# Sharing the low-part weight split between the Pool and Vector engines in the pair loops and at the layer change, with first-half projection units and transposes interleaved on the Tensor engine

A Trainium2 kernel in raw Bass, reviewed for correctness before it was run.

## The reference

~~~python
import jax, jax.numpy as jnp
from jax import lax
import numpy as np
D_MODEL = 1024
BATCH = 1
SEQ = 512
DEPTH = 2
CHUNK = 64
HEAD_DIM = 64
ROT_DIM = HEAD_DIM // 4
ROPE_THETA = 500000.0
RMS_EPS = 1e-6
LN_EPS = 1e-6
NEG_INF = -1e30
FOX_HEADS = 8
FOX_WIDTH = FOX_HEADS * HEAD_DIM
FOX_BLOCK = 128
DSA_HEADS = 8
DSA_WIDTH = DSA_HEADS * HEAD_DIM
IDX_HEADS = 8
IDX_DIM = 64
DSA_TOPK = 256
DSA_BLOCK = 64
FOX_SPLITS = (FOX_WIDTH, FOX_WIDTH, FOX_WIDTH, FOX_HEADS, FOX_WIDTH)
DSA_SPLITS = (DSA_WIDTH, DSA_WIDTH, DSA_WIDTH, IDX_HEADS * IDX_DIM, IDX_DIM, IDX_HEADS, DSA_WIDTH)
IN0_DIM = sum(FOX_SPLITS) + sum(DSA_SPLITS)
MIX0_WIDTH = FOX_WIDTH + DSA_WIDTH
CHK_HEADS = 16
CHK_WIDTH = CHK_HEADS * HEAD_DIM
CHK_LEFT_CHUNKS = 8
MAX_REL_DIST = 128
CHK_SPLITS = (CHK_WIDTH, CHK_WIDTH, CHK_WIDTH, CHK_WIDTH)
IN1_DIM = sum(CHK_SPLITS)
kernel_name = "hybrid_fox_dsa_chunkattn_sandwich"
def rms_norm(x, g):
    xf = x.astype(jnp.float32)
    y = xf * lax.rsqrt(jnp.mean(xf * xf, axis=-1, keepdims=True) + RMS_EPS)
    return (y * g.astype(jnp.float32)).astype(x.dtype)
def layer_norm(x, g, b):
    xf = x.astype(jnp.float32)
    mu = jnp.mean(xf, axis=-1, keepdims=True)
    xc = xf - mu
    y = xc * lax.rsqrt(jnp.mean(xc * xc, axis=-1, keepdims=True) + LN_EPS)
    return (y * g.astype(jnp.float32) + b.astype(jnp.float32)).astype(x.dtype)
def take_cols(h, sizes):
    out, off = [], 0
    for n in sizes:
        out.append(h[..., off:off + n])
        off += n
    return out
def to_heads(t, n_heads):
    return t.reshape(t.shape[0], t.shape[1], n_heads, HEAD_DIM)
def rope_tables(positions):
    inv_freq = ROPE_THETA ** (-jnp.arange(0, ROT_DIM, 2, dtype=jnp.float32) / ROT_DIM)
    ang = positions.astype(jnp.float32)[..., None] * inv_freq
    return jnp.cos(ang), jnp.sin(ang)
def apply_partial_rope(t, cos, sin):
    half = ROT_DIM // 2
    c = cos[:, :, None, :].astype(t.dtype)
    s = sin[:, :, None, :].astype(t.dtype)
    t1, t2, tp = t[..., :half], t[..., half:ROT_DIM], t[..., ROT_DIM:]
    return jnp.concatenate([t1 * c - t2 * s, t2 * c + t1 * s, tp], axis=-1)
def forgetting_attention(q, k, v, f_logit):
    B, S, H, D = q.shape
    F = jnp.cumsum(jax.nn.log_sigmoid(f_logit.astype(jnp.float32)), axis=1)
    Fh = F.transpose(0, 2, 1)
    scale = D ** -0.5
    key_pos = jnp.arange(S)
    def block(i):
        start = i * FOX_BLOCK
        qb = lax.dynamic_slice_in_dim(q, start, FOX_BLOCK, axis=1)
        Fq = lax.dynamic_slice_in_dim(Fh, start, FOX_BLOCK, axis=2)
        s = jnp.einsum('bqhd,bkhd->bhqk', qb, k, preferred_element_type=jnp.float32) * scale
        s = s + Fq[..., None] - Fh[:, :, None, :]
        q_pos = start + jnp.arange(FOX_BLOCK)
        causal = key_pos[None, :] <= q_pos[:, None]
        s = jnp.where(causal[None, None], s, NEG_INF)
        p = jax.nn.softmax(s, axis=-1)
        return jnp.einsum('bhqk,bkhd->bqhd', p.astype(v.dtype), v)
    out = lax.map(block, jnp.arange(S // FOX_BLOCK))
    return out.transpose(1, 0, 2, 3, 4).reshape(B, S, H * D)
def dsa_attention(q, k, v, iq, ik, iw, top_k):
    B, S, H, D = q.shape
    scale = D ** -0.5
    idx_scale = (IDX_HEADS * IDX_DIM) ** -0.5
    key_pos = jnp.arange(S)
    def block(i):
        start = i * DSA_BLOCK
        qb = lax.dynamic_slice_in_dim(q, start, DSA_BLOCK, axis=1)
        iqb = lax.dynamic_slice_in_dim(iq, start, DSA_BLOCK, axis=1)
        iwb = lax.dynamic_slice_in_dim(iw, start, DSA_BLOCK, axis=1)
        q_pos = start + jnp.arange(DSA_BLOCK)
        limit = (q_pos // CHUNK + 1) * CHUNK
        admissible = key_pos[None, :] < limit[:, None]
        rel = jax.nn.relu(jnp.einsum('bqhd,bkd->bqhk', iqb, ik, preferred_element_type=jnp.float32))
        score = jnp.einsum('bqhk,bqh->bqk', rel, iwb.astype(jnp.float32)) * idx_scale
        score = jnp.where(admissible[None], score, NEG_INF)
        _, sel = lax.top_k(score, top_k)
        ksel = jax.vmap(lambda kb, ib: kb[ib])(k, sel)
        vsel = jax.vmap(lambda vb, ib: vb[ib])(v, sel)
        s = jnp.einsum('bqhd,bqkhd->bhqk', qb, ksel, preferred_element_type=jnp.float32) * scale
        ok = sel < limit[None, :, None]
        s = jnp.where(ok[:, None], s, NEG_INF)
        p = jax.nn.softmax(s, axis=-1)
        return jnp.einsum('bhqk,bqkhd->bqhd', p.astype(v.dtype), vsel)
    out = lax.map(block, jnp.arange(S // DSA_BLOCK))
    return out.transpose(1, 0, 2, 3, 4).reshape(B, S, H * D)
def chunk_band_attention(q, k, v, rel_table):
    B, S, H, D = q.shape
    scale = D ** -0.5
    left = CHK_LEFT_CHUNKS * CHUNK
    band = left + CHUNK
    kp = jnp.pad(k, ((0, 0), (left, 0), (0, 0), (0, 0)))
    vp = jnp.pad(v, ((0, 0), (left, 0), (0, 0), (0, 0)))
    i = jnp.arange(CHUNK)
    j = jnp.arange(band)
    dist = i[:, None] - j[None, :] + left
    bucket = jnp.clip(dist, -MAX_REL_DIST, MAX_REL_DIST) + MAX_REL_DIST
    bias = rel_table[:, bucket].astype(jnp.float32)
    def block(c):
        start = c * CHUNK
        qb = lax.dynamic_slice_in_dim(q, start, CHUNK, axis=1)
        kb = lax.dynamic_slice_in_dim(kp, start, band, axis=1)
        vb = lax.dynamic_slice_in_dim(vp, start, band, axis=1)
        s = jnp.einsum('bqhd,bkhd->bhqk', qb, kb, preferred_element_type=jnp.float32) * scale
        s = s + bias[None]
        valid = j >= left - start
        s = jnp.where(valid[None, None, None, :], s, NEG_INF)
        p = jax.nn.softmax(s, axis=-1)
        return jnp.einsum('bhqk,bkhd->bqhd', p.astype(vb.dtype), vb)
    out = lax.map(block, jnp.arange(S // CHUNK))
    return out.transpose(1, 0, 2, 3, 4).reshape(B, S, H * D)
def even_layer(x, cos, sin, pre_g, post_g, w_in, b_forget, idx_k_g, idx_k_b, w_out, top_k):
    B, S, _ = x.shape
    h = rms_norm(x, pre_g)
    proj = jnp.einsum('bsd,de->bse', h, w_in)
    fq, fk, fv, f_logit, f_gate, dq, dk, dv, iq, ik, iw, d_gate = take_cols(proj, FOX_SPLITS + DSA_SPLITS)
    fox = forgetting_attention(to_heads(fq, FOX_HEADS), to_heads(fk, FOX_HEADS),
                               to_heads(fv, FOX_HEADS), f_logit + b_forget)
    fox = fox * jax.nn.silu(f_gate)
    dq = apply_partial_rope(to_heads(dq, DSA_HEADS), cos, sin)
    dk = apply_partial_rope(to_heads(dk, DSA_HEADS), cos, sin)
    dv = to_heads(dv, DSA_HEADS)
    iq = apply_partial_rope(iq.reshape(B, S, IDX_HEADS, IDX_DIM), cos, sin)
    ik = apply_partial_rope(layer_norm(ik, idx_k_g, idx_k_b)[:, :, None, :], cos, sin)[:, :, 0, :]
    dsa = dsa_attention(dq, dk, dv, iq, ik, iw, top_k) * jax.nn.silu(d_gate)
    y = jnp.einsum('bse,ed->bsd', jnp.concatenate([fox, dsa], axis=-1), w_out)
    return x + rms_norm(y, post_g)
def odd_layer(x, pre_g, post_g, w_in, rel_table, w_out):
    h = rms_norm(x, pre_g)
    proj = jnp.einsum('bsd,de->bse', h, w_in)
    cq, ck, cv, c_gate = take_cols(proj, CHK_SPLITS)
    att = chunk_band_attention(to_heads(cq, CHK_HEADS), to_heads(ck, CHK_HEADS),
                               to_heads(cv, CHK_HEADS), rel_table)
    y = jnp.einsum('bse,ed->bsd', att * jax.nn.silu(c_gate), w_out)
    return x + rms_norm(y, post_g)
def setup_inputs(seed: int = 0) -> dict:
    key = jax.random.key(seed)
    ks = jax.random.split(key, 12)
    n_even = (DEPTH + 1) // 2
    n_odd = DEPTH // 2
    f32 = jnp.float32
    x = jax.random.normal(ks[0], (BATCH, SEQ, D_MODEL), f32)
    positions = jnp.broadcast_to(jnp.arange(SEQ, dtype=jnp.int32), (BATCH, SEQ))
    pre_norm_g = 1.0 + 0.05 * jax.random.normal(ks[1], (DEPTH, D_MODEL), f32)
    post_norm_g = 1.0 + 0.05 * jax.random.normal(ks[2], (DEPTH, D_MODEL), f32)
    w_in_even = jax.random.normal(ks[3], (n_even, D_MODEL, IN0_DIM), f32) * D_MODEL ** -0.5
    b_forget = jax.random.uniform(ks[4], (n_even, FOX_HEADS), f32, minval=1.0, maxval=5.0)
    idx_k_g = 1.0 + 0.05 * jax.random.normal(ks[5], (n_even, IDX_DIM), f32)
    idx_k_b = 0.02 * jax.random.normal(ks[6], (n_even, IDX_DIM), f32)
    w_out_even = jax.random.normal(ks[7], (n_even, MIX0_WIDTH, D_MODEL), f32) * MIX0_WIDTH ** -0.5
    w_in_odd = jax.random.normal(ks[8], (n_odd, D_MODEL, IN1_DIM), f32) * D_MODEL ** -0.5
    rel_bias = 0.5 * jax.random.normal(ks[9], (n_odd, CHK_HEADS, 2 * MAX_REL_DIST + 1), f32)
    w_out_odd = jax.random.normal(ks[10], (n_odd, CHK_WIDTH, D_MODEL), f32) * CHK_WIDTH ** -0.5
    return {"x": x, "positions": positions, "pre_norm_g": pre_norm_g, "post_norm_g": post_norm_g,
            "w_in_even": w_in_even, "b_forget": b_forget, "idx_k_g": idx_k_g, "idx_k_b": idx_k_b,
            "w_out_even": w_out_even, "w_in_odd": w_in_odd, "rel_bias": rel_bias, "w_out_odd": w_out_odd}
def reference(x, positions, pre_norm_g, post_norm_g, w_in_even, b_forget, idx_k_g, idx_k_b,
              w_out_even, w_in_odd, rel_bias, w_out_odd):
    seq = x.shape[1]
    top_k = min(DSA_TOPK, seq // 4)
    cos, sin = rope_tables(positions)
    for layer in range(DEPTH):
        if layer % 2 == 0:
            e = layer // 2
            x = even_layer(x, cos, sin, pre_norm_g[layer], post_norm_g[layer], w_in_even[e],
                           b_forget[e], idx_k_g[e], idx_k_b[e], w_out_even[e], top_k)
        else:
            o = layer // 2
            x = odd_layer(x, pre_norm_g[layer], post_norm_g[layer], w_in_odd[o], rel_bias[o], w_out_odd[o])
    return x
_drawn_inputs = setup_inputs
def setup_inputs(seed=0):
    import zlib
    import numpy as np
    out = dict(_drawn_inputs(seed))
    spreads = {}
    factors = {}
    for name, (base, spread) in spreads.items():
        noise = np.random.default_rng([zlib.crc32(name.encode()), seed]).standard_normal(out[name].shape)
        drawn = base * np.exp(spread * noise) if base else spread * noise
        out[name] = __import__('jax').numpy.asarray(drawn.astype(out[name].dtype))
    for name, factor in factors.items():
        out[name] = (out[name] * factor).astype(out[name].dtype)
    return out
~~~

## The kernel before

This version passed the check below.

Parts that the change does not touch are left out, as marked.

~~~python
from contextlib import ExitStack, contextmanager
import numpy as np
import concourse.bass as bass
from concourse import mybir
F32 = mybir.dt.float32
F32R = mybir.dt.float32r
BF16 = mybir.dt.bfloat16
I32 = mybir.dt.int32
ALU = mybir.AluOpType
ACT = mybir.ActivationFunctionType
AX = mybir.AxisListType
P = 128
D = 1024
S = 512
KT = D // P
NT = S // P
HD = 64
ROT = HD // 4
PAIRS = 8
FOX_PAIRS = 4
IDX_UNITS = 4
IDX_HEADS = 8
SMALL = 80
F_ROW, IW_ROW = 64, 72
TOPK = min(256, S // 4)
ROUNDS = TOPK // 8
CHUNK = 64
REL = 128
TAB = 2 * REL + 1
EXT = 640
THETA = 500000.0
EPS = 1e-6
NEG = -1e30
TAKEN = -3e38
BIG = 3e38
SCALE = HD ** -0.5
IDX_SCALE = (IDX_HEADS * HD) ** -0.5
OFF = [0, 128, 384, 768]
PACK = 1280
W_OFF = [None, 0, 256, 640]
W_PACK = 1152
KOFF = [0, 512, 896, 1152]
TWO_PI = 2 * np.pi
PI_HI = 6.28125
PI_MID = float(np.float32(0.0019350051879882812))
PI_LO = float(np.float32(TWO_PI - PI_HI - PI_MID))
PI_MAX = 3.1415925
ROUND_MAGIC = 12582912.0
SWAP = [i + 8 if i < 8 else i - 8 if i < 16 else i for i in range(32)]
GROUPS = [(0, [3]), (1, [3]), (0, [2]), (1, [2]), (0, [1, 0]), (1, [1, 0])]
class Steps:
# ... lines 52 to 62 left out
    def loop(self, count, per_turn):
        base, n = self.base, self.n
        with self.eng.Fori(0, count) as i:
            self.base, self.n = base + n + i * per_turn, 0
            yield i
# ... lines 68 to 72 left out
def alone(eng):
    eng.nop(nofuse=True)
def trunk_program(nc, x, positions, pre_g, post_g, w_units, w_small, b_forget, idx_g, idx_b,
                  rel_bias, rope_consts, out, neg_f_dram, ext_dram):
    with ExitStack() as ctx:
        def sb(name, shape, dt=F32):
            return ctx.enter_context(nc.sbuf_tensor(name, shape, dt))
        def sem(name):
            return ctx.enter_context(nc.semaphore(name))
        bank = [ctx.enter_context(nc.psum_tensor(f"bank{i}", [P, S], F32)) for i in range(8)]
# ... lines 83 to 92 left out
        mix_lo = sb("mix_lo", [P, PAIRS, S], F32R)
        w_raw = sb("w_raw", [P, 4, D])
        w_hi = sb("w_hi", [P, 4, D], F32R)
        w_lo = sb("w_lo", [P, 4, D], F32R)
        q_hi = sb("q_hi", [P, S], F32R)
        q_lo = sb("q_lo", [P, S], F32R)
# ... lines 99 to 178 left out
        x_added = sem("x_added")
        w_hi_ready = sem("w_hi_ready")
        w_lo_ready = sem("w_lo_ready")
        unit_used = sem("unit_used")
        ws_hi_ready = sem("ws_hi_ready")
# ... lines 184 to 233 left out
        def _(sp):
# ... lines 235 to 242 left out
            sp.dma_start(pos_i, positions.partition_broadcast(P)).then_inc(rope_landed, 16)
            sp.dma_start(w_raw[:, 0, :], w_units[0]).then_inc(raw_landed[0], 16)
            for half in range(2):
                for col, src in ((0, idx_g), (1, idx_b)):
# ... lines 247 to 249 left out
            for j in range(1, 4):
                sp.dma_start(w_raw[:, j, :], w_units[j]).then_inc(raw_landed[j], 16)
            def load_round(r, first):
                for j in range(4):
                    sp.wait_ge(w_lo_ready, 4 * (r - 1) + j + 1)
                    sp.dma_start(w_raw[:, j, :], w_units[first + j]).then_inc(raw_landed[j], 16)
            with sp.Fori(0, 10) as i:
                load_round(i + 1, 4 * i + 4)
            with sp.Fori(0, 12) as i:
                load_round(i + 11, 4 * i + 36)
            with sp.Fori(0, 2) as i:
                load_round(i + 23, 4 * i + 76)
            for t in range(NT):
                sp.wait_ge(x_added, NT + t + 1)
                sp.dma_start(out[t * P:(t + 1) * P, :], xt[:, t, :]).then_inc(out_stored, 16)
            sp.wait_ge(out_stored, 16 * NT)
        @block.gpsimd
        def _(pool):
            st = Steps(pool, pool_steps)
            pool.memset(half_neg[:, :], -0.5)
            pool.memset(sel_bias[:, 0:P], 0.0)
            pool.memset(ident[:, :], 0.0)
            pool.memset(causal_b[:, :], 0.0)
            st.done(pool.memset(chunk_b[:, :], 0.0))
            st.done(pool.affine_select(out=ident[:, :], in_=ident[:, :], compare_op=ALU.not_equal, fill=1.0,
                                       base=0, pattern=[[-1, P]], channel_multiplier=1))
            pool.affine_select(out=causal_b[:, :], in_=causal_b[:, :], compare_op=ALU.is_ge, fill=NEG,
                               base=0, pattern=[[-1, P]], channel_multiplier=1)
            pool.memset(chunk_b[0:CHUNK, CHUNK:P], NEG)
            pool.memset(sel_bias[0:CHUNK, CHUNK:P], NEG)
            pool.tensor_copy(ident_b[:, :], ident[:, :]).then_inc(consts_ready, 1)
            def x_rstd(layer, t):
                pool.wait_ge(sumsq_ready, NT * layer + t + 1)
                st.done(pool.tensor_scalar(mean_sq[:, layer, 0, t:t + 1], sum_sq[:, layer, 0, t, 0:1],
                                           1.0 / D, EPS, ALU.mult, ALU.add))
                pool.tensor_tensor(rstd[:, layer, 0, t:t + 1], mean_sq[:, layer, 0, t:t + 1],
                                   half_neg[:, 0:1], ALU.pow).then_inc(rstd_ready, 1)
            def y_rstd(layer, t):
                pool.wait_ge(ysq_ready, NT * layer + t + 1)
                both = sum_sq[:, layer, 1, t, :]
                st.done(pool.tensor_tensor(both[:, 0:1], both[:, 0:1], both[:, 1:2], ALU.add))
                st.done(pool.tensor_scalar(mean_sq[:, layer, 1, t:t + 1], both[:, 0:1],
                                           1.0 / D, EPS, ALU.mult, ALU.add))
                pool.tensor_tensor(rstd[:, layer, 1, t:t + 1], mean_sq[:, layer, 1, t:t + 1],
                                   half_neg[:, 0:1], ALU.pow).then_inc(yrstd_ready, 1)
            def normalise(g):
                for h in range(2):
                    pool.wait_ge(inv_ready, 2 * g + h + 1)
                    alone(pool)
                    for t in (3, 2, 1, 0):
                        seg = probs[:, h, OFF[t]:OFF[t] + (t + 1) * P]
                        pool.tensor_scalar(seg, seg, row_inv[:, 4 * h + t:4 * h + t + 1], 0.0,
                                           ALU.mult, ALU.add).then_inc(probs_ready, 1)
            def load_fox_bias(pair):
                src = neg_f_dram[pair].rearrange("(o n) -> o n", o=1).partition_broadcast(P)
                pool.dma_start(bias[:, :, :].rearrange("p h s -> p (h s)"), src).then_inc(bias_landed, 16)
            def load_chk_bias(pair):
                rows = ext_dram[pair].rearrange("(h n) -> h n", h=2)[:, P - 1:P - 1 + P * (EXT - 1)]
                src = rows.rearrange("h (p w) -> p h w", w=EXT - 1)[:, :, 0:S]
                pool.dma_start(bias[:, :, :], src).then_inc(bias_landed, 16)
            for t in range(NT):
                x_rstd(0, t)
            pool.wait_ge(normed_ready, NT)
            pool.dma_start(g_pre[:, :], pre_g[1:2, :].partition_broadcast(P)).then_inc(gpre_landed[1], 16)
            pool.wait_ge(ik_var_ready, 1)
            pool.tensor_tensor(ik_stat[:, 2, :], ik_stat[:, 1, :], half_neg[:, :], ALU.pow)\
                .then_inc(ik_rstd_ready, 1)
            pool.wait_ge(neg_f_ready, 1)
            pool.dma_start(neg_f_dram.rearrange("a (b s) -> (a b) s", b=2), small[F_ROW:F_ROW + 8, :])\
                .then_inc(neg_f_stored, 16)
            pool.wait_ge(neg_f_stored, 16)
            load_fox_bias(0)
            for r, j in ((1, 2), (1, 3), (2, 0), (2, 1)):
                pool.wait_ge(w_lo_ready, 4 * r + j)
                pool.wait_ge(w_hi_ready, 4 * r + j + 1)
                pool.tensor_tensor(w_lo[:, j, :], w_raw[:, j, :], w_hi[:, j, :].bitcast(F32), ALU.subtract)\
                    .then_inc(w_lo_ready, 1)
            pool.wait_ge(ext_ready, 1)
            pool.dma_start(ext_dram.rearrange("a (h p w) -> (a h) p w", h=2, p=P),
                           ext.rearrange("h (o w) -> h o w", o=1).to_broadcast([16, P, EXT]))\
                .then_inc(ext_stored, 16)
            with pool.Fori(0, 3) as g:
                normalise(g)
                pool.wait_ge(scored, 6 * g + 6)
                load_fox_bias(g + 1)
            with pool.Fori(3, 8) as g:
                normalise(g)
            pool.wait_ge(ext_stored, 16)
            pool.dma_start(g_post[:, :], post_g[0:1, :].partition_broadcast(P)).then_inc(gpost_landed, 16)
            pool.wait_ge(scored, 24)
            load_chk_bias(0)
            for t in range(2):
                y_rstd(0, t)
            for t in range(2):
                x_rstd(1, t)
            for t in range(2, NT):
                y_rstd(0, t)
            pool.wait_ge(y_read, NT)
            pool.dma_start(g_post[:, :], post_g[1:2, :].partition_broadcast(P)).then_inc(gpost_landed, 16)
            for t in range(2, NT):
                x_rstd(1, t)
            with pool.Fori(0, 7) as i:
                normalise(i + 8)
                pool.wait_ge(scored, 6 * i + 54)
                load_chk_bias(i + 1)
            normalise(15)
            for t in range(NT):
                y_rstd(1, t)
        @block.scalar
        def _(act):
            st = Steps(act, act_steps)
            def split_hi(r, j, first=False):
                act.wait_ge(raw_landed[j], 16 * r + 16)
                if not first:
                    act.wait_ge(unit_used, 4 * r + j - 3)
                act.activation(w_hi[:, j, :], w_raw[:, j, :], ACT.Copy).then_inc(w_hi_ready, 1)
            def x_square(layer, t):
                if layer == 0:
                    act.wait_ge(x_landed[t], 16)
                else:
                    act.wait_ge(x_added, t + 1)
                if layer or t:
                    act.wait_ge(sumsq_ready, NT * layer + t)
                if layer:
                    act.wait_ge(ysq_ready, 2 if t < 2 else 4)
                act.activation(squares[:, :], xt[:, t, :], ACT.Square,
                               accum_out=sum_sq[:, layer, 0, t, 0:1]).then_inc(sumsq_ready, 1)
            def h_high(layer, t):
                for half in range(2):
                    n = 2 * (NT * layer + t) + half
                    act.wait_ge(xt_ready, n + 1)
                    act.activation(h_hi[:, 4 * half:4 * half + 4, t * P:(t + 1) * P],
                                   tile_bank[t][half][:, :].rearrange("p (k s) -> p k s", k=4),
                                   ACT.Copy).then_inc(h_hi_ready, 1)
            def y_square(layer, t):
                if t % 2 == 0:
                    act.wait_ge(y_ready, 2 * layer + t // 2 + 1)
                else:
                    act.wait_ge(unit_used, 4 * ((9, 21)[layer] + t) + 4)
# ... lines 389 to 442 left out
            def project(a, r):
                split_hi(r + 1, 0)
                q_high(a, r, False, bank[0])
                split_hi(r + 1, 1)
                k_high(a, r, False, bank[1])
                v_stage(a, r)
                split_hi(r + 1, 2)
# ... lines 450 to 494 left out
            for j in range(4):
                split_hi(0, j, first=True)
            act.wait_ge(small_done, 1)
            act.activation(small, bank[0][0:SMALL, :], ACT.Copy).then_inc(small_ready, 1)
# ... lines 499 to 501 left out
            act.activation(fa, fa, ACT.Ln, bias=1.0).then_inc(fl_ready, 1)
            q_high(0, 0, False)
            act.wait_ge(angle_ready, 2)
            act.activation(sin_t[:, :], rope_b[:, :], ACT.Sin).then_inc(sine_ready, 1)
# ... lines 506 to 518 left out
            split_hi(1, 0)
            k_high(0, 0, False)
            split_hi(1, 1)
            idx_high(0, ik_hi)
# ... lines 523 to 538 left out
            body(0, 0, "fox")
            with act.Fori(1, 3) as g:
                body(g, g, "fox")
            with act.Fori(3, 7) as g:
                body(g, g, "dsa")
            last_body(7, 7, 9)
            def out_norms(layer, r, last):
                for j in (2, 3):
                    split_hi(r + 2, j)
                y_square(layer, 0)
                y_square(layer, 1)
                split_hi(r + 3, 0)
                if not last:
                    x_square(1, 0)
                split_hi(r + 3, 1)
                if not last:
                    x_square(1, 1)
                split_hi(r + 3, 2)
                split_hi(r + 3, 3)
                if not last:
                    h_high(1, 0)
                    h_high(1, 1)
                y_square(layer, 2)
                if not last:
                    split_hi(r + 4, 0)
                    split_hi(r + 4, 1)
                    split_hi(r + 4, 2)
                y_square(layer, 3)
                if not last:
                    x_square(1, 2)
                    split_hi(r + 4, 3)
                    x_square(1, 3)
                    h_high(1, 2)
                    h_high(1, 3)
            out_norms(0, 9, False)
            project(8, 13)
            with act.Fori(0, 7) as i:
                body(i + 8, i, "chk", 4)
            last_body(15, 7, 21)
            out_norms(1, 21, True)
        @block.vector
        def _(dve):
            st = Steps(dve, dve_steps)
            def split_lo(r, j):
                dve.wait_ge(w_hi_ready, 4 * r + j + 1)
                dve.tensor_tensor(w_lo[:, j, :], w_raw[:, j, :], w_hi[:, j, :].bitcast(F32), ALU.subtract)\
                    .then_inc(w_lo_ready, 1)
            def x_scale(layer, t):
                dve.wait_ge(rstd_ready, NT * layer + t + 1)
                if t == 0:
                    dve.wait_ge(gpre_landed[layer], 16)
                if layer and t >= 2:
                    dve.wait_ge(xt_ready, 2 * (NT * layer + t - 1))
                dve.scalar_tensor_tensor(out=normed[layer][t], in0=xt[:, t, :], scalar=rstd[:, layer, 0, t:t + 1],
                                         in1=g_pre[:, :], op0=ALU.mult, op1=ALU.mult).then_inc(normed_ready, 1)
            def h_low(layer, t):
                for half in range(2):
                    dve.wait_ge(h_hi_ready, 2 * (NT * layer + t) + half + 1)
                    ks = slice(4 * half, 4 * half + 4)
                    dve.tensor_tensor(h_lo[:, ks, t * P:(t + 1) * P],
                                      tile_bank[t][half][:, :].rearrange("p (k s) -> p k s", k=4),
                                      h_hi[:, ks, t * P:(t + 1) * P].bitcast(F32),
                                      ALU.subtract).then_inc(h_lo_ready, 1)
            def y_scale(layer, t):
                dve.wait_ge(yrstd_ready, NT * layer + t + 1)
                if t == 0:
                    dve.wait_ge(gpost_landed, 16 * (layer + 1))
                for half in range(2):
                    cols = slice(half * S, (half + 1) * S)
                    ins = dve.scalar_tensor_tensor(out=y_normed[:, t % 2, cols], in0=tile_bank[t][half][:, :],
                                                   scalar=rstd[:, layer, 1, t:t + 1], in1=g_post[:, cols],
                                                   op0=ALU.mult, op1=ALU.mult)
                ins.then_inc(y_read, 1)
                dve.wait_ge(y_read, NT * layer + t + 1)
                dve.tensor_tensor(xt[:, t, :], xt[:, t, :], y_normed[:, t % 2, :], ALU.add).then_inc(x_added, 1)
            def rope(src, scale, dst=rope_b):
                alone(dve)
                st.done(dve.stream_shuffle(rope_a[:, :], src, SWAP))
                a = st.mark(dve.scalar_tensor_tensor(out=rope_a[:, :], in0=rope_a[:, :], scalar=scale,
                                                     in1=sin_t[:, :], op0=ALU.mult, op1=ALU.mult))
# ... lines 619 to 622 left out
            def q_low(a, r, rotary, src=proj_bank[0]):
# ... lines 624 to 628 left out
                if rotary:
                    dve.tensor_tensor(q_lo[:, :], rope_b[:, :], q_hi[:, :].bitcast(F32), ALU.subtract)\
                        .then_inc(q_ready, 1)
                else:
                    dve.scalar_tensor_tensor(out=q_lo[:, :], in0=src[:, :], scalar=SCALE,
                                             in1=q_hi[:, :].bitcast(F32), op0=ALU.mult, op1=ALU.subtract)\
                        .then_inc(q_ready, 1)
            def k_low(a, r, rotary, src=proj_bank[1]):
                if rotary:
                    src = k_roped
                dve.wait_ge(k_hi_ready, a + 1)
                dve.tensor_tensor(k_lo[:, :], src[:, :], k_hi[:, :].bitcast(F32), ALU.subtract)\
                    .then_inc(k_ready, 1)
            def k_rope(a, r):
# ... lines 643 to 679 left out
                        st.wait(found[t - 1])
                        alone(dve)
                        last = st.mark(dve.match_replace(row, best8[:, t - 1, :], row, TAKEN))
                    st.wait(last)
                    alone(dve)
            def mix_pair(g):
                dve.wait_ge(pv_done, 2 * g + 2)
                wait_past(dve, mix_lo_ready, g)
                dve.wait_ge(gate_ready, g + 1)
                dve.scalar_tensor_tensor(out=mix[:, :], in0=pv_bank[:, :], scalar=0.5, in1=gate,
                                         op0=ALU.mult, op1=ALU.mult).then_inc(mixed, 1)
            def mix_low(g, pair):
                dve.wait_ge(mix_hi_ready, g + 1)
                dve.tensor_tensor(mix_lo[:, pair, :], mix[:, :], mix_hi[:, pair, :].bitcast(F32), ALU.subtract)\
                    .then_inc(mix_lo_ready, 1)
            def project(a, r):
                split_lo(r + 1, 0)
                q_low(a, r, False, bank[0])
                split_lo(r + 1, 1)
                k_low(a, r, False, bank[1])
                split_lo(r + 1, 2)
                gate_make(a)
                split_lo(r + 1, 3)
            def first_scores(g, kind):
                if kind == "fox":
                    dve.wait_ge(bias_landed, 16 * g + 16)
                if kind == "chk":
                    dve.wait_ge(bias_landed, 64 + 16 * (g - 8) + 16)
                wait_past(dve, pt_ready, 6 * g)
                score(g, 0, kind)
                score(g, 1, kind)
            def body(g, pair, kind, nxt, shift=0, rounds=(0, 0)):
                r = g + 2 + shift
                first_scores(g, kind)
                for n in range(2, 6):
                    score(g, n, kind)
                split_lo(r + 1, 0)
                inverse(g, 0)
                inverse(g, 1)
                q_low(g + 1, r, nxt == "dsa")
                if nxt == "dsa":
                    k_rope(g + 1, r)
                split_lo(r + 1, 1)
                k_low(g + 1, r, nxt == "dsa")
                search(rounds[0])
                split_lo(r + 1, 2)
                search(rounds[1])
                mix_pair(g)
                gate_make(g + 1)
                mix_low(g, pair)
                split_lo(r + 1, 3)
            def last_body(g, pair, kind, r):
                first_scores(g, kind)
                for n in range(2, 6):
                    score(g, n, kind)
                inverse(g, 0)
                inverse(g, 1)
                for j in range(4):
                    split_lo(r + 1, j)
                split_lo(r + 2, 0)
                mix_pair(g)
                mix_low(g, pair)
                split_lo(r + 2, 1)
            x_scale(0, 0)
            x_scale(0, 1)
            x_scale(0, 2)
            h_low(0, 0)
            x_scale(0, 3)
            h_low(0, 1)
            dve.wait_ge(ws_hi_ready, 1)
            dve.tensor_tensor(ws_lo[:, :, :], ws_raw, ws_hi[:, :, :].bitcast(F32), ALU.subtract)\
                .then_inc(ws_lo_ready, 1)
            h_low(0, 2)
            h_low(0, 3)
            split_lo(0, 0)
            split_lo(0, 1)
            dve.wait_ge(rope_landed, 32)
            st.done(dve.tensor_copy(angle, pos_i))
            st.done(dve.tensor_scalar(angle, angle, rope_c[:, 0:1], None, ALU.mult))
# ... lines 759 to 785 left out
            st.done(dve.tensor_scalar(stat[0], stat[0], 1.0 / HD, None, ALU.mult))
            st.done(dve.tensor_tensor(ik_c, ik, spread(0), ALU.subtract))
            st.done(dve.tensor_tensor(ik_sq, ik_c, ik_c, ALU.mult))
            st.done(dve.tensor_reduce(stat[1], ik_sq, AX.X, ALU.add))
            dve.tensor_scalar(stat[1], stat[1], 1.0 / HD, EPS, ALU.mult, ALU.add).then_inc(ik_var_ready, 1)
            q_low(0, 0, False)
            dve.wait_ge(ik_rstd_ready, 1)
            dve.tensor_tensor(ik_dup[:, :, 0, :], ik_c, spread(2), ALU.mult)
            dve.tensor_tensor(ik_dup[:, :, 1, :], ik_c, spread(2), ALU.mult).then_inc(ik_dup_ready, 1)
            split_lo(0, 2)
            dve.wait_ge(sine_ready, 2)
            dve.tensor_scalar(sin_t[:, :], sin_t[:, :], rope_c[:, 1:2], None, ALU.mult)
# ... lines 798 to 800 left out
            def idx_low(n, hi, lo):
                dve.wait_ge(i_roped, n + 1)
                dve.wait_ge(i_hi_ready, n + 1)
                dve.tensor_tensor(lo, roped_buf[n % 2][:, :], hi.bitcast(F32), ALU.subtract).then_inc(i_lo_ready, 1)
            def query_rope(j):
                dve.wait_ge(unit_used, j + 3)
# ... lines 807 to 817 left out
                    dve.wait_ge(relu_ready, s + 1)
                    if h == 0:
                        dve.tensor_scalar(row, relu[:, s % 2, 0:w], weight, None, ALU.mult).then_inc(relu_used, 1)
                    else:
                        dve.wait_ge(relu_used, s - 2)
                        dve.scalar_tensor_tensor(out=row, in0=relu[:, s % 2, 0:w], scalar=weight, in1=row,
                                                 op0=ALU.mult, op1=ALU.add).then_inc(relu_used, 1)
            dve.wait_ge(ik_t_ready, 1)
            st.done(dve.tensor_scalar(ik_gained, bank[2][:, :], ik_gb[:, 0:1], ik_gb[:, 1:2], ALU.mult, ALU.add))
            idx_rope(0, ik_gained)
            split_lo(0, 3)
            k_low(0, 0, False)
            idx_low(0, ik_hi, ik_lo)
            query_rope(0)
            split_lo(1, 0)
            query_low(0)
            index_steps(0, 6)
            split_lo(1, 1)
            query_rope(1)
            query_low(1)
            st.done(dve.memset(ones8, 1.0))
            dve.wait_ge(fl_ready, 1)
            st.done(dve.tensor_scalar(fz, fz, 0.0, None, ALU.min))
            st.done(dve.tensor_tensor(fz, fa, fz, ALU.subtract))
            dve.tensor_tensor_scan(small[rows, :], ones8, fz, 0.0, ALU.mult, ALU.add).then_inc(neg_f_ready, 1)
            dve.wait_ge(neg_f_ready, 1)
            index_steps(6, 12)
            query_rope(2)
            query_low(2)
            left = EXT - TAB
            dve.tensor_copy(ext[:, left:EXT], tab[:, ::-1])
            dve.tensor_copy(ext[:, 0:left], tab[:, TAB - 1:TAB].to_broadcast([16, left])).then_inc(ext_ready, 1)
            index_steps(12, 18)
            query_rope(3)
            query_low(3)
            index_steps(18, 24)
            dve.wait_ge(w_lo_ready, 10)
            split_lo(2, 2)
            dve.wait_ge(relu_used, 24)
            for t in (1, 2, 3):
                end = W_OFF[t] + (t + 1) * P
                last = st.mark(dve.memset(work[0:CHUNK, end - CHUNK:end], NEG))
            gate_make(0)
            split_lo(2, 3)
            st.wait(last)
            rounds = (3, 2)
            assert 3 * sum(rounds) + 1 == ROUNDS
            body(0, 0, "fox", "fox", rounds=rounds)
            with st.loop(2, 6 * sum(rounds)) as i:
                body(i + 1, i + 1, "fox", "fox", rounds=rounds)
            body(3, 3, "fox", "dsa", rounds=(1, 0))
            for t in (1, 2, 3):
                w = (t + 1) * P
                last = st.mark(dve.tensor_scalar(sel_bias[:, OFF[t]:OFF[t] + w], work[:, W_OFF[t]:W_OFF[t] + w],
                                                 TAKEN, NEG, ALU.not_equal, ALU.mult))
            st.wait(last)
            dve.wait_ge(consts_ready, 1)
            with st.loop(3, 6) as i:
                body(i + 4, i + 4, "dsa", "dsa")
            last_body(7, 7, "dsa", 9)
            def out_norms(layer, r, last):
                for j in (2, 3):
                    split_lo(r + 2, j)
                y_scale(layer, 0)
                y_scale(layer, 1)
                for j in range(4):
                    split_lo(r + 3, j)
                    if not last and j < 2:
                        x_scale(1, j)
                if not last:
                    h_low(1, 0)
                    h_low(1, 1)
                if not last:
                    split_lo(r + 4, 0)
                y_scale(layer, 2)
                if not last:
                    split_lo(r + 4, 1)
                y_scale(layer, 3)
                if not last:
                    x_scale(1, 2)
                    split_lo(r + 4, 2)
                    x_scale(1, 3)
                    split_lo(r + 4, 3)
                    h_low(1, 2)
                    h_low(1, 3)
            out_norms(0, 9, False)
            project(8, 13)
            with st.loop(7, 0) as i:
                body(i + 8, i, "chk", "chk", 4)
            last_body(15, 7, "chk", 21)
            out_norms(1, 21, True)
        @block.tensor
        def _(pe):
            def transpose_x(layer, t):
                pe.wait_ge(normed_ready, NT * layer + t + 1)
                if layer:
                    pe.wait_ge(y_read, t + 1)
                for half in range(2):
                    for k in range(4):
                        src = normed[layer][t][:, (4 * half + k) * P:(4 * half + k + 1) * P]
                        ins = pe.transpose(tile_bank[t][half][:, k * P:(k + 1) * P], src, ident[:, :])
                    ins.then_inc(xt_ready, 1)
            def three_passes(dst, a_hi, a_lo, b_hi, b_lo, start, stop):
                pe.matmul(dst, a_hi, b_hi, start=start, stop=False)
                pe.matmul(dst, a_hi, b_lo, start=False, stop=False)
                return pe.matmul(dst, a_lo, b_hi, start=False, stop=stop)
            def unit(r, j, dst, first=0, last=S):
                pe.wait_ge(w_lo_ready, 4 * r + j + 1)
                toks = slice(first, last)
                for k in range(KT):
                    cols = slice(k * P, (k + 1) * P)
                    ins = three_passes(dst[:, toks], w_hi[:, j, cols], w_lo[:, j, cols], h_hi[:, k, toks],
                                       h_lo[:, k, toks], k == 0, k == KT - 1)
                if last == S:
                    ins.then_inc(unit_used, 1)
            def unit_q(a, r):
                wait_past(pe, v_staged, a)
                unit(r, 0, proj_bank[0])
            def unit_k(a, r):
                wait_past(pe, gate_ready, a)
                unit(r, 1, proj_bank[1])
            def unit_v(a, r, rotary=False):
                if rotary:
                    pe.wait_ge(roped, 2 * (a - 4) + 1)
                else:
                    pe.wait_ge(q_ready, a + 1)
                unit(r, 2, proj_bank[0])
            def unit_g(a, r, rotary=False):
                if rotary:
                    pe.wait_ge(roped, 2 * (a - 4) + 2)
# ... lines 948 to 956 left out
            def scores(g, n, kind):
# ... lines 958 to 963 left out
                for t in tiles:
                    w = (t + 1) * P
                    dst, cols = group_bank[n], slice(t * P, (t + 1) * P)
                    ins = three_passes(dst[:, col:col + w], q_hi[rows, cols], q_lo[rows, cols],
                                       k_hi[rows, 0:w], k_lo[rows, 0:w], True, kind == "dsa")
                    if kind != "dsa":
                        mask = causal_b if kind == "fox" else chunk_b
                        ins = pe.matmul(dst[:, col + w - P:col + w], ident_b[:, :], mask[:, :], start=False, stop=True)
                    col += w
                ins.then_inc(scores_ready, 1)
# ... lines 974 to 1045 left out
            def out_part(layer, r, k, t, n):
                j, toks, cols = k % 4, slice(t * P, (t + 1) * P), slice(n * S, (n + 1) * S)
                pe.wait_ge(w_lo_ready, 4 * r + j + 1)
                pe.wait_ge(mix_lo_ready, PAIRS * layer + k + 1)
                return three_passes(tile_bank[t][n][:, :], mix_hi[:, k, toks], mix_lo[:, k, toks],
                                    w_hi[:, j, cols], w_lo[:, j, cols], k == 0, k == KT - 1)
            def out_tile(layer, r, k, t):
                out_part(layer, r, k, t, 0)
# ... lines 1054 to 1098 left out
            pe.wait_ge(k_ready, 1)
            unit(0, 3, proj_bank[1])
            def index_scores(j):
                pe.wait_ge(i_lo_ready, j + 2)
                for s in range(6 * j, 6 * j + 6):
                    t, h = s % 3 + 1, s // 3
                    if s >= 3:
                        pe.wait_ge(relu_ready, s - 2)
                    rows, w, cols = slice(HD * (h % 2), HD * (h % 2) + HD), (t + 1) * P, slice(t * P, (t + 1) * P)
                    three_passes(score_bank[s % 3][:, 0:w], iq_hi[rows, j, cols], iq_lo[rows, j, cols],
                                 ik_hi[rows, 0:w], ik_lo[rows, 0:w], True, True).then_inc(idx_ready, 1)
            index_scores(0)
            pe.wait_ge(i_roped, 2)
            unit(1, 0, proj_bank[0])
            index_scores(1)
            pe.wait_ge(i_roped, 3)
            unit(1, 1, proj_bank[1])
            index_scores(2)
            pe.wait_ge(i_roped, 4)
            unit(1, 2, proj_bank[0])
            index_scores(3)
            pe.wait_ge(i_roped, 5)
            unit(1, 3, proj_bank[1])
            pe.wait_ge(relu_ready, 24)
            body(0, "fox", "fox")
            with pe.Fori(1, 3) as g:
                body(g, "fox", "fox")
            body(3, "fox", "dsa")
            with pe.Fori(4, 7) as g:
                body(g, "dsa", "dsa")
            last_body(7, "dsa", 0, 9)
            second_half(0, 11)
            pe.wait_ge(h_lo_ready, 3 * NT)
            first_banks = (bank[0], bank[1], proj_bank[0], proj_bank[1])
            for j in range(4):
                unit(13, j, first_banks[j], 0, S // 2)
            transpose_x(1, 2)
            transpose_x(1, 3)
            pe.wait_ge(h_lo_ready, 4 * NT)
            for j in range(4):
                unit(13, j, first_banks[j], S // 2, S)
            with pe.Fori(8, 15) as g:
                body(g, "chk", "chk", 4)
            last_body(15, "chk", 1, 21)
            second_half(1, 23)
def unit_columns(w, first, width, pair):
    cols = w[:, first + pair * P:first + pair * P + P]
    return cols.reshape(KT, P, P).transpose(1, 0, 2).reshape(P, KT * P)
def kernel(x, positions, pre_norm_g, post_norm_g, w_in_even, b_forget, idx_k_g, idx_k_b,
           w_out_even, w_in_odd, rel_bias, w_out_odd):
    import concourse.bacc as bacc
    from concourse.bass_utils import run_bass_kernel_spmd
    w0, w1 = np.asarray(w_in_even)[0], np.asarray(w_in_odd)[0]
    fq, fk, fv, ff, fg = 0, 512, 1024, 1536, 1544
    dq, dk, dv, iq, ik, iw, dg = 2056, 2568, 3080, 3592, 4104, 4168, 4176
    units = [unit_columns(w0, c, P, 0) for c in (fq, fk)]
    units += [unit_columns(w0, iq, P, j) for j in range(IDX_UNITS)]
    units += [unit_columns(w0, c, P, 0) for c in (fv, fg)]
    units += [unit_columns(w0, c, P, p) for p in (1, 2, 3) for c in (fq, fk, fv, fg)]
    units += [unit_columns(w0, c, P, p) for p in range(4) for c in (dq, dk, dv, dg)]
    units += [np.asarray(w_out_even)[0, k * P:(k + 1) * P] for k in range(KT)]
    units += [unit_columns(w1, c, P, p) for p in range(PAIRS) for c in (0, D, 2 * D, 3 * D)]
    units += [np.asarray(w_out_odd)[0, k * P:(k + 1) * P] for k in range(KT)]
    small = np.concatenate([w0[:, ik:ik + HD], w0[:, ff:ff + 8], w0[:, iw:iw + 8]], axis=1)
    small = small.reshape(KT, P, SMALL).transpose(1, 0, 2).reshape(P, KT * SMALL)
    row = np.arange(P) % HD
    rotated = row < ROT
    freq = (THETA ** (-np.arange(0, ROT, 2) / ROT)).astype(np.float32)
    rope_consts = np.stack([np.where(rotated, freq[row % (ROT // 2)], 0),
                            np.where(rotated, np.where(row < ROT // 2, -1, 1), 0),
                            rotated, ~rotated], axis=1).astype(np.float32)
    arrays = {
        "x": np.ascontiguousarray(np.asarray(x)[0]),
        "positions": np.ascontiguousarray(np.asarray(positions)),
# ... lines 1173 to 1181 left out
    }
    nc = bacc.Bacc("TRN2", target_bir_lowering=False, num_devices=1)
    args = [nc.dram_tensor(n, a.shape, mybir.dt.from_np(a.dtype), kind="ExternalInput").ap()
            for n, a in arrays.items()]
    out = nc.dram_tensor("out", (S, D), F32, kind="ExternalOutput").ap()
    neg_f_dram = nc.dram_tensor("neg_f", (4, 2 * S), F32, kind="Internal").ap()
    ext_dram = nc.dram_tensor("ext", (PAIRS, 2 * P * EXT), F32, kind="Internal").ap()
# ... lines 1189 to 1192 left out
~~~

## The change

The Vector engine is relieved of one low-part weight subtraction per pair iteration. Pool gets its own `split_lo`, which produces unit 0 of the next weight round before it normalises the probabilities. The shared counter `w_lo_ready` keeps the two engines in unit order, with an `after_pool` wait wherever Vector takes over from Pool. At the layer change Pool also takes one unit of round 13, and the Tensor engine interleaves the last two transposes with the half-width projection units.

~~~diff
--- before.py
+++ after.py
@@ -291,8 +291,13 @@
                 st.done(pool.tensor_scalar(mean_sq[:, layer, 1, t:t + 1], both[:, 0:1],
                                            1.0 / D, EPS, ALU.mult, ALU.add))
                 pool.tensor_tensor(rstd[:, layer, 1, t:t + 1], mean_sq[:, layer, 1, t:t + 1],
                                    half_neg[:, 0:1], ALU.pow).then_inc(yrstd_ready, 1)
+            def split_lo(r, j):
+                pool.wait_ge(w_lo_ready, 4 * r + j)
+                pool.wait_ge(w_hi_ready, 4 * r + j + 1)
+                pool.tensor_tensor(w_lo[:, j, :], w_raw[:, j, :], w_hi[:, j, :].bitcast(F32), ALU.subtract)\
+                    .then_inc(w_lo_ready, 1)
             def normalise(g):
                 for h in range(2):
                     pool.wait_ge(inv_ready, 2 * g + h + 1)
                     alone(pool)
@@ -319,22 +324,22 @@
                 .then_inc(neg_f_stored, 16)
             pool.wait_ge(neg_f_stored, 16)
             load_fox_bias(0)
             for r, j in ((1, 2), (1, 3), (2, 0), (2, 1)):
-                pool.wait_ge(w_lo_ready, 4 * r + j)
-                pool.wait_ge(w_hi_ready, 4 * r + j + 1)
-                pool.tensor_tensor(w_lo[:, j, :], w_raw[:, j, :], w_hi[:, j, :].bitcast(F32), ALU.subtract)\
-                    .then_inc(w_lo_ready, 1)
+                split_lo(r, j)
             pool.wait_ge(ext_ready, 1)
             pool.dma_start(ext_dram.rearrange("a (h p w) -> (a h) p w", h=2, p=P),
                            ext.rearrange("h (o w) -> h o w", o=1).to_broadcast([16, P, EXT]))\
                 .then_inc(ext_stored, 16)
             with pool.Fori(0, 3) as g:
+                split_lo(g + 3, 0)
                 normalise(g)
                 pool.wait_ge(scored, 6 * g + 6)
                 load_fox_bias(g + 1)
-            with pool.Fori(3, 8) as g:
+            with pool.Fori(3, 7) as g:
+                split_lo(g + 3, 0)
                 normalise(g)
+            normalise(7)
             pool.wait_ge(ext_stored, 16)
             pool.dma_start(g_post[:, :], post_g[0:1, :].partition_broadcast(P)).then_inc(gpost_landed, 16)
             pool.wait_ge(scored, 24)
             load_chk_bias(0)
@@ -343,13 +348,15 @@
             for t in range(2):
                 x_rstd(1, t)
             for t in range(2, NT):
                 y_rstd(0, t)
+            split_lo(13, 2)
+            for t in range(2, NT):
+                x_rstd(1, t)
             pool.wait_ge(y_read, NT)
             pool.dma_start(g_post[:, :], post_g[1:2, :].partition_broadcast(P)).then_inc(gpost_landed, 16)
-            for t in range(2, NT):
-                x_rstd(1, t)
             with pool.Fori(0, 7) as i:
+                split_lo(i + 14, 0)
                 normalise(i + 8)
                 pool.wait_ge(scored, 6 * i + 54)
                 load_chk_bias(i + 1)
             normalise(15)
@@ -578,9 +585,11 @@
             out_norms(1, 21, True)
         @block.vector
         def _(dve):
             st = Steps(dve, dve_steps)
-            def split_lo(r, j):
+            def split_lo(r, j, after_pool=False):
+                if after_pool:
+                    dve.wait_ge(w_lo_ready, 4 * r + j)
                 dve.wait_ge(w_hi_ready, 4 * r + j + 1)
                 dve.tensor_tensor(w_lo[:, j, :], w_raw[:, j, :], w_hi[:, j, :].bitcast(F32), ALU.subtract)\
                     .then_inc(w_lo_ready, 1)
             def x_scale(layer, t):
@@ -712,15 +721,14 @@
                 r = g + 2 + shift
                 first_scores(g, kind)
                 for n in range(2, 6):
                     score(g, n, kind)
-                split_lo(r + 1, 0)
                 inverse(g, 0)
                 inverse(g, 1)
                 q_low(g + 1, r, nxt == "dsa")
                 if nxt == "dsa":
                     k_rope(g + 1, r)
-                split_lo(r + 1, 1)
+                split_lo(r + 1, 1, after_pool=True)
                 k_low(g + 1, r, nxt == "dsa")
                 search(rounds[0])
                 split_lo(r + 1, 2)
                 search(rounds[1])
@@ -850,10 +858,9 @@
             index_steps(12, 18)
             query_rope(3)
             query_low(3)
             index_steps(18, 24)
-            dve.wait_ge(w_lo_ready, 10)
-            split_lo(2, 2)
+            split_lo(2, 2, after_pool=True)
             dve.wait_ge(relu_used, 24)
             for t in (1, 2, 3):
                 end = W_OFF[t] + (t + 1) * P
                 last = st.mark(dve.memset(work[0:CHUNK, end - CHUNK:end], NEG))
@@ -894,11 +901,10 @@
                     split_lo(r + 4, 1)
                 y_scale(layer, 3)
                 if not last:
                     x_scale(1, 2)
-                    split_lo(r + 4, 2)
                     x_scale(1, 3)
-                    split_lo(r + 4, 3)
+                    split_lo(r + 4, 3, after_pool=True)
                     h_low(1, 2)
                     h_low(1, 3)
             out_norms(0, 9, False)
             project(8, 13)
@@ -1131,10 +1137,10 @@
             pe.wait_ge(h_lo_ready, 3 * NT)
             first_banks = (bank[0], bank[1], proj_bank[0], proj_bank[1])
             for j in range(4):
                 unit(13, j, first_banks[j], 0, S // 2)
-            transpose_x(1, 2)
-            transpose_x(1, 3)
+                if j >= 2:
+                    transpose_x(1, j)
             pe.wait_ge(h_lo_ready, 4 * NT)
             for j in range(4):
                 unit(13, j, first_banks[j], S // 2, S)
             with pe.Fori(8, 15) as g:
~~~

## The check

The check is the build for the chip, then a run in the instruction-level simulator with its race detector on. The run must end, and the outputs must be finite and agree with the reference within bounds. The ways it can end:

A. it passes
B. a data race: two accesses to the same memory (SBUF, PSUM or DRAM) that nothing orders, a PSUM bank conflict among them
C. a semaphore race: a wait that different increments can meet, or an increment or clear that is not ordered with a wait and can change what the wait sees
D. deadlock or hang: instructions wait on each other for ever, whether the build finds the cycle, the simulator stops, or the run times out
E. NaN or inf turns up in an output or on the way
F. wrong values: finite, but they differ from the reference by more than the check allows
G. a read of memory that was never written or still holds another tile's data, or an access out of bounds
H. the build refuses the kernel: no space, an operand or instruction that the hardware rules do not allow, or a check of the builder such as low-precision accumulation
I. the chip stops the program with an error

## The review, before the run

**Rule for `w_lo_ready`.** Unit (r, j) must raise the counter from 4r+j to 4r+j+1, and exactly one engine must do so. Pool waits for 4r+j and for `w_hi_ready` 4r+j+1. Vector waits for 4r+j only where `after_pool=True`. SP's reload of `w_raw` and PE's reads of `w_lo` trust this count.

**First layer, pairs 0 to 6.** Vector's `body` has `r = g + 2 + shift`, so with shift 0 the removed unit was (g+3, 0), rounds 3 to 9. Pool runs `split_lo(g + 3, 0)` for g = 0..2 and 3..6, which covers the same rounds. Vector's (3,1) waits for 13, and Pool's (4,0) waits for 16. `last_body(7, 7, "dsa", 9)` starts at (10,0) after Vector's own (9,3). Safe.

**Deadlock there.** Pool now waits for `w_hi_ready` before `normalise(g)`. Previously Vector made the same wait before `inverse`, on which `normalise` depends. No new cycle appears.

**Reuse of slots.** ACT's `split_hi` waits `unit_used >= 4r+j-3`, so a Pool write that follows `w_hi_ready` comes after PE's reads of the old `w_lo`. Safe in the first layer.

**Layer change.** Vector does (13,0) and (13,1), Pool does (13,2) after 54, and Vector does (13,3) after 55. `x_rstd(1, 2)` follows Pool's split, which depends only on (13,1) and ACT, both reachable. Moving `x_rstd` ahead of `wait_ge(y_read, NT)` is harmless.

**PE reordering.** `transpose_x(1, 2)` needs `x_scale(1, 2)`, which waits `xt_ready` 10; `x_scale(1, 3)` waits 12. Neither needs a transpose that now sits behind `unit(13, 3)`. The output banks and the order of `xt_ready` increments are unchanged. Safe.

**Second layer: the place that deserves the least trust.** Vector calls `project(8, 13)`, which is unchanged and still contains `split_lo(r + 1, 0)`. That is unit (14,0). The loop then calls `body(i + 8, i, "chk", "chk", 4)`, so r = i+14 and the unit removed from `body` is (i+15, 0), rounds 15 to 21. Pool's new line is `split_lo(i + 14, 0)`, rounds 14 to 20, which is one round early.

At i = 0 both engines therefore run the subtraction for (14,0):
- Pool waits `w_lo_ready >= 56`, true after (13,3), and `w_hi_ready >= 57`.
- Vector's call in `project` has no `after_pool` and waits only `w_hi_ready >= 57`.
- Neither waits for the other, and both write all of `w_lo[:, 0, :]`. ACT's `split_hi(14, 0)` releases both.

That is an unordered write against write. The values are equal, but a race detector goes by ordering and not by values.

**What follows.** Whichever increment comes first makes 57. This lets SP's `load_round(15, …)` overwrite `w_raw[:, 0, :]` while the other engine may still be reading it. It also lets PE read `w_lo` for (14,0) while the other engine may still be writing it.

Both increments of `w_lo_ready` are also unordered, so a wait for 57 can be met by either. After `project` the count can be 61 instead of 60. Vector's `split_lo(15, 1, after_pool=True)` then passes its wait for 61 although Pool has not made (15,0), which comes only at i = 1.

Round 21 unit 0 is never split by anyone. The totals still meet: 61 + 21 + 6 = 88 = 4·22. The count therefore suggests no hang, and without a detector the result would be a stale low part in the output projection.

**Which report comes first.** The two conflicting `tensor_tensor` instructions become ready on the same `w_hi_ready` value. Their overlap precedes the second increment. A data race on `w_lo` is the most likely first report, with a semaphore race on `w_lo_ready` next.

**Other checks.** Pool already ran this same subtract with these dtypes, so the build should accept it. `split_lo` takes no `st` step, so the `per_turn` counts hold. Numerics in the first layer are unchanged.

A 3%, B 66%, C 23%, D 2%, E 0%, F 4%, G 1%, H 1%, I 0%.
Forecast: B.

## The result

The version failed with a data race.

~~~text
RaceCondition: Single-core race (core 0)
WRITE(w_lo) without proper synchronization with prior op WRITE(w_lo) which is DVE instruction #479, but this WRITE is only synchronized with DVE instructions through #478.
Prior Instruction I-2249 : DVE TensorTensor wait:S[w_hi_ready]>=57 out=[dt.float32r@w_lo_set:[[4096, 128], [1, 1024]]] in=[dt.float32@w_raw_set:[[4096, 128], [1, 1024]], dt.float32@w_hi_set:[[4096, 128], [1, 1024]]] op=AluOpType.subtract  update:S[w_lo_ready]++1
Current Instruction I-442 :  PL TensorTensor wait:S[w_hi_ready]>=R[Pool_tmp_439] out=[dt.float32r@w_lo_set:[[4096, 128], [1, 1024]]] in=[dt.float32@w_raw_set:[[4096, 128], [1, 1024]], dt.float32@w_hi_set:[[4096, 128], [1, 1024]]] op=AluOpType.subtract  update:S[w_lo_ready]++1
~~~

## The repair

A later version passed the same check. Against the failing version:

~~~diff
--- before.py
+++ after.py
@@ -349,19 +349,19 @@
                 x_rstd(1, t)
             for t in range(2, NT):
                 y_rstd(0, t)
             split_lo(13, 2)
             for t in range(2, NT):
                 x_rstd(1, t)
             pool.wait_ge(y_read, NT)
             pool.dma_start(g_post[:, :], post_g[1:2, :].partition_broadcast(P)).then_inc(gpost_landed, 16)
             with pool.Fori(0, 7) as i:
-                split_lo(i + 14, 0)
+                split_lo(i + 15, 0)
                 normalise(i + 8)
                 pool.wait_ge(scored, 6 * i + 54)
                 load_chk_bias(i + 1)
             normalise(15)
             for t in range(NT):
                 y_rstd(1, t)
         @block.scalar
         def _(act):
             st = Steps(act, act_steps)
~~~

## Why

**The fault.** After the change, low parts of the weights are made by two engines under one rule: each unit (r, j) is subtracted once and raises `w_lo_ready` from 4r+j to 4r+j+1. One of the new lines on Pool, `split_lo(i + 14, 0)`, names the wrong round.

The change removes `split_lo(r + 1, 0)` from Vector's `body`, where `r = g + 2 + shift`.
- In the first layer shift is 0, so the removed unit is (g+3, 0). Pool's `split_lo(g + 3, 0)` takes its place exactly.
- In the second layer the call is `body(i + 8, i, "chk", "chk", 4)`, so r = i+14 and the removed unit is (i+15, 0), rounds 15 to 21. Pool makes rounds 14 to 20.

Unit (14,0) already had a maker. Vector calls `project(8, 13)` before its loop, and `project` still holds `split_lo(r + 1, 0)`, which is (14,0).

**How the message arises.**
- Vector's subtraction in `project` waits only for `w_hi_ready` ≥ 4·14+0+1 = 57. That is the prior instruction in the report, `wait:S[w_hi_ready]>=57`, DVE #479.
- Pool's subtraction waits for `w_lo_ready` ≥ 56 and for `w_hi_ready` at a register value. On trip i = 0 that value is also 57.
- The report does not print the register. A later trip is ruled out as far as the code shows: `normalise(8)` first waits for `inv_ready`, and Vector's `inverse` calls come after `project`.

Neither engine waits for the other's write, and both write the whole of `w_lo[:, 0, :]`.

The limit "only synchronized with DVE instructions through #478" fits the code. ACT's `split_hi(14, 0)` waits for `unit_used` ≥ 53. The half-width `unit(13, 0, …)` that raises `unit_used` to 53 stands behind `pe.wait_ge(h_lo_ready, 4 * NT)`, and Vector's last `h_low(1, 3)` raises `h_lo_ready` to 16. That `h_low` is the Vector work just before `project`, so the chain reaches it and stops one instruction short of the split. The numbering is inferred from code order and not printed.

**The repair.** One line changes: `split_lo(i + 14, 0)` becomes `split_lo(i + 15, 0)`.
- On trip 0 Pool waits for `w_lo_ready` ≥ 60, the value after Vector's (14,3) in `project`. The Pool write therefore follows every Vector split of round 14, #479 among them.
- Vector's `split_lo(r + 1, 1, after_pool=True)` then waits for 61, which only Pool's (15,0) can now make.
- Rounds 15 to 21 each get unit 0 once: 60 + 7·4 = 88 = 4·22.

This is a cure and does not merely silence the check, since each unit again has one maker and the counter again names units. The repaired version keeps the first-layer Pool splits, `split_lo(13, 2)`, the moved `x_rstd` calls and the interleaved transposes, and it passes. Those lines are not the cause.

**Not settled.** The run ended at its first report, so the later effects are worked out from the code and not run.
- With (14,0) counted twice the counter stands at 61 once `project` and both copies are done.
- Vector's wait for 61 can pass before Pool makes (15,0).
- PE's `unit(15, 0, …)` and SP's reload for round 16 also take 61 as their `w_lo_ready` value.
- Unit (21,0) is made by nobody.

Which of these would change the output, and by how much, is not shown.

## On a chip

By the code it would do harm: the extra increment lets SP overwrite `w_raw` and lets PE read unit 0 one count early, and the low part of (21,0) is never made, so wrong values are likely, though two complete writes of (14,0) from intact inputs should store the same bytes. The Trainium skill's "Trainium Architecture — The Big Picture" says that engines synchronise only through semaphores, so nothing on the chip would order the two writers; no chip run is shown.

## The review in hindsight

The review was right in letter and cause. The deciding step was to work out round numbers separately for each caller: it found that `project(8, 13)` "still contains `split_lo(r + 1, 0)`" and that the unit removed from the second-layer `body` is (i+15, 0) while Pool makes (i+14, 0). It then showed that both (14,0) writers wait for the same `w_hi_ready` value; the report prints 57 for Vector's wait and a register for Pool's.

One consequence was drawn too narrowly: "without a detector the result would be a stale low part in the output projection". The count of 61 also satisfies `pe.wait_ge(w_lo_ready, 4 * r + j + 1)` for (15,0) and SP's wait in `load_round(16, …)`. PE's `unit` has no other wait for the new `w_hi`, so the high part of unit 0 could be stale too unless the `v_staged` wait in `unit_q` or lines left out order it. That did not affect the forecast.

## What to carry to other kernels

When a loop's work moves from one engine to another, write out the item each trip handled before and the item it handles now, for every call site with its own offset or shift. A prologue that makes the first item of the loop shifts the range, so an index that is right in one loop can be one too low in the next. Matching totals on a shared counter prove little: here one unit was made twice, one never, and the sum still came out. Two writers of one buffer that wait on the same third engine are not ordered with each other by that wait, even if they write equal values.
